# A change to a kernel

A Trainium2 kernel in Tile. Each change is traced through the code before it is run; then its result is given, and at the end why.

## The inputs

From the reference program:

~~~python
D_MODEL = 1024
BATCH = 1
SEQ = 1024
DEPTH = 1
HEAD_DIM = 64
ATTN_GROUPS = ((128, 1), (512, 4), (2048, 16))
ATTN_HEADS_PER_GROUP = 4
ATTN_HEADS = ATTN_HEADS_PER_GROUP * len(ATTN_GROUPS)
ATTN_WIDTH = ATTN_HEADS * HEAD_DIM
BAND_BLOCK = 128
RET_HEADS = 6
RET_QK_DIM = 64
RET_V_DIM = 128
RET_QK_WIDTH = RET_HEADS * RET_QK_DIM
RET_V_WIDTH = RET_HEADS * RET_V_DIM
RET_CHUNK = 128
MEM_LEN = 256
MEM_HEADS = 4
MEM_HEAD_DIM = 128
MEM_WIDTH = MEM_HEADS * MEM_HEAD_DIM
N_BRANCHES = 3
IN_WIDTH = 3 * ATTN_WIDTH + 2 * RET_QK_WIDTH + 2 * RET_V_WIDTH + MEM_WIDTH
D_FF = 2816
CONV_WIDTH = 3
ROPE_THETA = 10000.0
EPS = 1e-6
NEG_INF = -1e30
kernel_name = 'hybrid_dilated_retention_memory_encoder'
_first_inputs = setup_inputs
_narrow_inputs = setup_inputs
~~~

The reference program's inputs, by name, type and shape:

~~~text
x: float32 [1, 1024, 1024]
mem: float32 [1, 256, 1024]
g_mix: float32 [1, 1024]
w_in: float32 [1, 1024, 5120]
w_mem_kv: float32 [1, 1024, 1024]
g_mem: float32 [1, 1024]
ret_decay_fwd: float32 [1, 6]
ret_decay_bwd: float32 [1, 6]
g_ret: float32 [1, 768]
w_proj_attn: float32 [1, 768, 1024]
w_proj_ret: float32 [1, 768, 1024]
w_proj_mem: float32 [1, 512, 1024]
w_gate: float32 [1, 1024, 3072]
b_gate: float32 [1, 3072]
w_out: float32 [1, 1024, 1024]
g_ffn: float32 [1, 1024]
w_up: float32 [1, 1024, 5632]
conv_w: float32 [1, 3, 5632]
conv_b: float32 [1, 5632]
w_down: float32 [1, 2816, 1024]
g_final: float32 [1024]
~~~

## The kernel

This version passes the check below. Parts that the changes do not touch are left out, as marked.

~~~python
from contextlib import ExitStack
import numpy as np
import concourse.bass as bass
import concourse.tile as tile
from concourse import mybir
from concourse.masks import make_identity
from concourse._compat import with_exitstack
F32 = mybir.dt.float32
F32R = mybir.dt.float32r
AF = mybir.ActivationFunctionType
ALU = mybir.AluOpType
AX = mybir.AxisListType
P = 128
D = 1024
S = 1024
KT = D // P
NT = S // P
MEM = 256
DFF = 2816
NEG = -1e30
EPS = 1e-6
AH_W = 768
# ... lines 23 to 28 stand in the diff
    inv = f32(10000.0) ** (-(np.arange(0, 64, 2, dtype=f32) / f32(64)))
    ang = np.arange(S, dtype=f32)[:, None] * inv[None, :].astype(f32)
    cos, sin = np.cos(ang).T.astype(f32), np.sin(ang).T.astype(f32)
    cosT = np.tile(cos, (4, 1))
    sinT = np.concatenate([-sin, sin, -sin, sin], 0)
    i = np.arange(P)[:, None]
    j = np.arange(2 * P)[None, :]
# ... lines 36 to 55 left out
def merge(a, b):
    out, i, j = [], 0, 0
    while i < len(a) or j < len(b):
        if j >= len(b) or (i < len(a) and i * len(b) <= j * len(a)):
            out.append(a[i])
            i += 1
        else:
            out.append(b[j])
            j += 1
    return out
def run(steps):
    for s in steps:
        s()
def tile_chunks(w, blocks):
    return np.stack([
        w[r0:r0 + nr, c0:c0 + n].reshape(nr // P, P, n).transpose(1, 0, 2).reshape(P, -1)
        for r0, nr, c0, n in blocks
    ])
def mixer_blocks():
    r = []
    qkv = lambda j: [("i", 0, D, OFF_QR + P * j, P), ("i", 0, D, OFF_KR + P * j, P),
# ... lines 77 to 89 stand in the diff
    for g in range(DFF // 256 + 1):
        if g < DFF // 256:
            for b in (2 * g, 2 * g + 1):
                r += [("u", 0, D, b * P, P), ("u", 0, D, DFF + b * P, P)]
        if g > 0:
            r += [("d", 256 * (g - 1), 256, 0, 512), ("d", 256 * (g - 1), 256, 512, 512)]
    return r
def col_blocks(w, c0, n):
    return tile_chunks(w, [(0, w.shape[0], c0 + P * i, P) for i in range(n)])
def lay_out(i):
    w_in, kv, up, down = (i[n][0] for n in ("w_in", "w_mem_kv", "w_up", "w_down"))
    pick = {"i": w_in, "m": kv, "u": up, "d": down}
    cols = lambda v: np.asarray(v).reshape(-1, P).T
    f, b = i["ret_decay_fwd"][0], i["ret_decay_bwd"][0]
    top = np.arange(P)[:, None] < 64
    vec = [cols(i["g_mix"]), cols(i["g_mem"]), cols(i["g_ret"]), cols(i["b_gate"]), cols(i["g_ffn"]),
# ... lines 106 to 122 left out
def encoder_block(ctx: ExitStack, tc: tile.TileContext, x, mem, vec, w_mix, w_gate, w_pa, w_pr, w_pm,
                  w_out, w_mlp, g_final, t_rope, t_mask, t_ret, t_zeta, out):
    nc = tc.nc
    PS = bass.MemoryType.PSUM
    out = out[0]
    def pool(name, **kw):
        kw.setdefault("bufs", 1)
        return tc.tile_pool(name=name, reuse_waits="tile", **kw)
    cst = ctx.enter_context(tc.tile_pool(name="cst", bufs=1))
    dram = ctx.enter_context(tc.tile_pool(name="dram", bufs=1, space=bass.MemoryType.DRAM))
    ident = cst.tile([P, P], F32, name="ident")
    make_identity(nc, ident)
    vt = cst.tile([P, 248], F32, name="vec")
    gmix, gmem, gret, bgate, gffn = vt[:, 0:8], vt[:, 8:16], vt[:, 16:22], vt[:, 22:46], vt[:, 46:54]
    cw = [vt[:, 54 + 44 * i:98 + 44 * i] for i in range(3)]
    cb = vt[:, 186:230]
    nhalf = cst.tile([P, 16], F32, name="nhalf")
# ... lines 140 to 145 stand in the diff
        nc.tensor.matmul(o, lh, rl, start=False, stop=False, **kw)
        nc.tensor.matmul(o, ll, rh, start=False, stop=last, **kw)
    def hilo(hi, lo, src):
        nc.scalar.copy(hi, src)
        nc.vector.tensor_sub(lo, src, hi.bitcast(F32))
    class WStream:
        def __init__(self, wp, specs, ahead=2, raw_bufs=3, bufs=3):
            self.wp, self.specs, self.raw_bufs, self.bufs = wp, specs, raw_bufs, bufs
            self.raw, self.done = [], []
            self.i, self.ahead = 0, ahead
        def _load(self):
            src, a, b = self.specs[len(self.raw)]
            t = self.wp.tile([P, a, b], F32, name="wraw", tag="wraw", bufs=self.raw_bufs)
            nc.sync.dma_start(t, src)
            self.raw.append(t)
        def _prep(self):
# ... lines 162 to 164 left out
            _, a, b = self.specs[i]
            h = self.wp.tile([P, a, b], F32R, name="wh", tag="wh", bufs=self.bufs)
            l = self.wp.tile([P, a, b], F32R, name="wl", tag="wl", bufs=self.bufs)
# ... lines 168 to 170 left out
        def preload(self, n):
            while len(self.raw) < n:
                self._load()
        def get(self):
            i = self.i
            self.i += 1
            while len(self.raw) < min(i + 1 + self.ahead, len(self.specs)):
                self._load()
            while len(self.done) < min(i + 2, len(self.specs)):
                self._prep()
            r = self.done[i]
            self.done[i] = None
            return r
    def chunk_spec(w, i, kt):
        return (w[i].rearrange("p (k c) -> p k c", k=kt), kt, w.shape[2] // kt)
    def rstd_of(pl, ssq, n, scale, bufs=2):
        r = pl.tile([P, n], F32, name="rstd", tag="rstd", bufs=bufs)
# ... lines 188 to 204 stand in the diff
    specs = [chunk_spec(w_mix, i, nr // P) for i, (_, _, nr, _, _) in enumerate(mixer_blocks())]
    order = [(1, w_pr, 6), (0, w_pa, 6), (2, w_pm, 4)]
    for bi, wp_, kt in order:
        gt = [chunk_spec(w_gate, bi * KT + c, KT) for c in range(KT)]
        pr = [chunk_spec(wp_, c, kt) for c in range(KT)]
# ... lines 210 to 216 stand in the diff
    rn = ExitStack()
    n_p = rn.enter_context(pool("n_p", side="right"))
    nTh = [n_p.tile([P, S], F32R, name=f"nTh{k}", tag="n", bufs=16) for k in range(KT)]
    nTl = [n_p.tile([P, S], F32R, name=f"nTl{k}", tag="n", bufs=16) for k in range(KT)]
    pm = ExitStack()
    psA = pm.enter_context(pool("psA", space=PS))
    def acc():
        return psA.tile([P, HALF], F32, name="acc", tag="acc", bufs=3)
    psb = {}
    def small_ps(tag):
        return lambda: psb["pool"].tile([P, HALF], F32, name="ps" + tag, tag=tag, bufs=psb["bufs"][tag])
    pss, pst, psu, psy = (small_ps(t) for t in "stuy")
    def attn_psum(st, name, **bufs):
        psb["pool"] = st.enter_context(pool("ps_" + name, space=PS))
        psb["bufs"] = bufs
    pairs = PAIRS
    com = pm.enter_context(pool("com"))
    rope = com.tile([P, 2, S], F32, name="rope")
# ... lines 235 to 262 stand in the diff
        return com.tile([P, 18], F32, name=nm)
    na, zz, acc_ = (sm18(f"ls{i}") for i in range(3))
    ee, z2 = na, na
    nc.vector.tensor_scalar(na, lg, -1.0, None, op0=ALU.mult)
    nc.vector.tensor_tensor(na, na, lg, op=ALU.min)
    nc.scalar.activation(ee, na, AF.Exp)
# ... lines 269 to 274 left out
        nc.vector.tensor_mul(acc_, acc_, z2)
        nc.vector.tensor_scalar(acc_, acc_, 1.0 / m, None, op0=ALU.add)
    nc.vector.tensor_mul(acc_, acc_, zz)
    nc.vector.tensor_scalar(lg, lg, 0.0, None, op0=ALU.min)
    nc.vector.scalar_tensor_tensor(lg, acc_, -2.0, lg, op0=ALU.mult, op1=ALU.add)
    nc.vector.tensor_mul(zeta, zeta, lg[:, 0:12])
# ... lines 281 to 302 stand in the diff
        return t.rearrange("p (r l) -> p r l", r=dil)[:, :, h * n:(h + 1) * n]
    def perm_in(t, dil):
        return t.rearrange("p (l r) -> p r l", r=dil)
    def rotary(dst, dil=1, scale=None):
        def ev(ps, h):
            c = slice(h * HALF, (h + 1) * HALF)
            sw = com.tile([P, HALF], F32, name="sw", tag="sw", bufs=2)
            t = com.tile([P, HALF], F32, name="rt", tag="rt", bufs=1)
            for q in range(4):
                o = q ^ 1
                nc.scalar.copy(sw[q * 32:(q + 1) * 32], ps[o * 32:(o + 1) * 32])
            if scale is None:
                nc.vector.tensor_mul(t, ps, rope[:, 0, c])
                nc.vector.tensor_mul(sw, sw, rope[:, 1, c])
            else:
                nc.vector.scalar_tensor_tensor(t, ps, scale, rope[:, 0, c], op0=ALU.mult, op1=ALU.mult)
                nc.vector.scalar_tensor_tensor(sw, sw, scale, rope[:, 1, c], op0=ALU.mult, op1=ALU.mult)
            nc.vector.tensor_add(perm_out(dst, dil, h), perm_in(t, dil), perm_in(sw, dil))
        return ev
    def copy_T(dst, dil=1):
        def ev(ps, h):
            nc.scalar.copy(perm_out(dst, dil, h), perm_in(ps, dil))
        return ev
    def split_T(hi, lo):
        def ev(ps, h):
            c = slice(h * HALF, (h + 1) * HALF)
            hilo(hi[:, c], lo[:, c], ps)
# ... lines 330 to 342 stand in the diff
                box["w"] = (W.get(), W.get())
            ps = acc()
            for i in range(2):
                t = 2 * t2 + i
                for k in range(KT):
                    wh, wl = box["w"][k // 4]
                    mm3(ps[:, i * 256:(i + 1) * 256], nTh[k][:, t * P:(t + 1) * P], nTl[k][:, t * P:(t + 1) * P],
                        wh[:, k % 4], wl[:, k % 4], k == 0, k == KT - 1)
# ... lines 351 to 357 stand in the diff
            def ev(ps, h):
                if st["g"] is None:
                    st["g"] = st["pool"].tile([P, 2, S], F32, name="g", tag="g", bufs=1)
                nc.scalar.copy(st["g"][:, i, h * HALF:(h + 1) * HALF], ps)
            return ev
        return proj_T(gev(0)) + proj_T(gev(1))
    def attn_ret(j, st, bp):
        loc = {}
        def decays():
            dt = loc["dt"] = bp.tile([P, 2, P], F32, name="dt", tag="dt")
            xi = loc["xi"] = bp.tile([P, 2, 2, P], F32, name="xi", tag="xi")
            for i in range(2):
                h = 2 * j + i
                nc.vector.tensor_scalar(dt[:, i], rett[:, 1], lg[:, 6 + h:7 + h], None, op0=ALU.mult)
                nc.vector.scalar_tensor_tensor(dt[:, i], rett[:, 0], lg[:, h:h + 1], dt[:, i],
# ... lines 373 to 377 left out
            loc["st"] = [bp.tile([P, NT, P], F32, name="stt", tag="st", bufs=2) for _ in range(2)]
# ... lines 379 to 397 left out
        def kv(i, b):
            s_ = loc["st"][i]
# ... lines 400 to 413 left out
        def scan(i):
            s_ = loc["st"][i]
# ... lines 416 to 428 left out
        def chunk(i, b):
# ... lines 430 to 435 left out
            pr = bp.tile([P, 4, P], F32, name="pr", tag="pr", bufs=2)
# ... lines 437 to 455 left out
        def finish(b, i):
            yn = loc["yn"]
            h = 2 * j + i
            pt = pst()
# ... lines 460 to 470 left out
        steps = [decays, lambda: knat(0), lambda: knat(1)]
# ... lines 472 to 477 left out
    DIL = (1, 4, 16)
    def dense_attn(g, s, st):
        st["q"], st["k"] = qk_tile("q"), qk_tile("k")
        st["v"] = com.tile([P, S], F32, name="va", tag="v", bufs=2)
        return (proj_T(rotary(st["q"], DIL[g])) + proj_T(rotary(st["k"], DIL[g]))
                + proj_T(copy_T(st["v"], DIL[g])))
# ... lines 484 to 495 left out
    def attn_dil(g, s, st, ap_, stats):
        loc = {}
# ... lines 498 to 500 left out
        dil = DIL[g]
        def begin():
            loc["V"] = ap_.tile([P, 11, P], F32, name="V", tag="V")
            loc["U"] = ap_.tile([P, S], F32, name="U", tag="U", bufs=4)
# ... lines 505 to 513 left out
        def tile_s(u_):
# ... lines 515 to 521 left out
            for a in range(2):
                q0, k0, _, _ = til[2 * tp + a]
                nc.tensor.matmul(ps[:, a * w:(a + 1) * w], st["q"][r, q0:q0 + P], st["k"][r, k0:k0 + w],
                                 start=True, stop=True)
            for a in range(2):
# ... lines 527 to 529 left out
                nc.vector.tensor_tensor_reduce(out=sm[:, a], in0=ps[:, a * w:(a + 1) * w], in1=mk, scale=-0.125,
                                               scalar=3e38, op0=ALU.add, op1=ALU.min,
                                               accum_out=nm[:, i, t:t + 1])
            for a in range(2):
                t = 2 * tp + a
                nc.scalar.activation(sm[:, a], sm[:, a], AF.Exp, bias=nm[:, i, t:t + 1], scale=-1.0,
                                     accum_out=l[:, i, t:t + 1])
# ... lines 537 to 541 left out
        def tile_o(u_):
# ... lines 543 to 550 left out
            pt = ap_.tile([P, nk, 2, P], F32, name="pt_s", tag="pt_s", bufs=2)
# ... lines 552 to 568 left out
        def tail():
            stats[g] = (loc["U"], loc["nm"], loc["l"])
# ... lines 571 to 575 left out
        steps = [begin] + [lambda b=b: vnat(b) for b in range((len(starts) + 3) // 4)]
        steps += [lambda t=t: second(t) for t in range(-2, 8)] + [tail]
        return steps
    def unperm(dst, u, dil, b):
        nr = dil // 2
        o = dst.rearrange("p (l r) -> p r l", r=dil)[:, b * nr:(b + 1) * nr, :]
        nc.scalar.copy(o, u.rearrange("p (r l) -> p r l", r=nr))
# ... lines 583 to 594 stand in the diff
            for b in range(2):
                W2 = ap_.tile([P, 4, 2, 64], F32, name="lw", tag="sm", bufs=3)
                nc.vector.tensor_copy(W2, loc["lse"][:, g, :, 4 * b:4 * b + 4].rearrange("p h t -> p t h")
                                      [:, :, :, None].to_broadcast([P, 4, 2, 64]))
                ps = pst()
                for a in range(4):
                    t = 4 * b + a
                    nc.tensor.transpose(ps[:, a * P:(a + 1) * P],
                                        W2[:, a].rearrange("p a b -> p (a b)"), ident)
                if DIL[g] == 1:
                    nc.scalar.copy(L[:, b * HALF:(b + 1) * HALF], ps)
                else:
                    unperm(L, ps, DIL[g], b)
            loc["L"].append(L)
        def comb(h):
            c = slice(h * HALF, (h + 1) * HALF)
            L = [t[:, c] for t in loc["L"]]
            m = ap_.tile([P, HALF], F32, name="cm", tag="sm", bufs=3)
            z = ap_.tile([P, HALF], F32, name="cz", tag="sm", bufs=3)
            nc.vector.tensor_tensor(m, L[0], L[1], op=ALU.max)
            nc.vector.tensor_tensor(m, m, L[2], op=ALU.max)
            for g in range(3):
                nc.vector.tensor_sub(L[g], L[g], m)
                nc.scalar.activation(L[g], L[g], AF.Exp)
            nc.vector.tensor_add(z, L[0], L[1])
# ... lines 620 to 675 stand in the diff
            for a in range(2):
                c = slice((2 * b + a) * P, (2 * b + a + 1) * P)
                mm3(pv[:, a], qh[:, c], ql[:, c], kh[:, h], kl[:, h], True, True)
            ml_ = cp.tile([P, 4], F32, name="mxl", tag="mxl", bufs=3)
            mx, l = ml_[:, 0:2], ml_[:, 2:4]
            pr = cp.tile([P, 2, MEM], F32, name="pm", tag="pm", bufs=3)
            nc.vector.tensor_reduce(mx, pv, axis=AX.X, op=ALU.max)
            nc.vector.tensor_scalar(mx, mx, -sc, None, op0=ALU.mult)
            for a in range(2):
                nc.scalar.activation(pr[:, a], pv[:, a], AF.Exp, bias=mx[:, a:a + 1], scale=sc,
                                     accum_out=l[:, a:a + 1])
            nc.vector.reciprocal(l, l)
            for a in range(2):
                nc.vector.tensor_scalar(pr[:, a], pr[:, a], l[:, a:a + 1], None, op0=ALU.mult)
            loc[b] = pr
        def tile_o(b):
            pr = loc.pop(b)
            ps = pst()
            pv = ps.rearrange("p (k t q) -> p k t q", k=2, t=2)
            for a in range(2):
                for k in range(2):
                    nc.tensor.transpose(pv[:, k, a], pr[:, a, k * P:(k + 1) * P], ident)
            ph = cp.tile([P, 2, 2 * P], F32R, name="pth", tag="pth", bufs=2)
            pl = cp.tile([P, 2, 2 * P], F32R, name="ptl", tag="ptl", bufs=2)
            hilo(ph.rearrange("p k c -> p (k c)"), pl.rearrange("p k c -> p (k c)"), ps)
            if b % 2 == 0:
                loc["u"] = psu()
            u = loc["u"]
            c = slice((b % 2) * 256, (b % 2 + 1) * 256)
            d = slice(h * P, (h + 1) * P)
# ... lines 706 to 757 stand in the diff
                box["w"] = W.get()
            wh, wl = box["w"]
            ps = alloc()
# ... lines 761 to 789 stand in the diff
    def accg():
        return psG.tile([P, HALF], F32, name="accg", tag="accg", bufs=8)
    mg_p = ctx.enter_context(pool("mg"))
# ... lines 793 to 798 stand in the diff
        wh, wl = w
        kt = wh.shape[1]
        ps = accg()
        c = slice(h * HALF, (h + 1) * HALF)
        for k in range(kt):
            mm3(ps, wh[:, k], wl[:, k], rh[k][:, c], rl[k][:, c], k == 0, k == kt - 1)
# ... lines 805 to 818 stand in the diff
            yl.append(b)
# ... lines 820 to 831 stand in the diff
            w = W.get()
            sg = sgs.pop((bi, c))
            for h in range(2):
                ps = gemm(w, yh, yl, h)
                cs = slice(h * HALF, (h + 1) * HALF)
                m = mg[c][:, cs]
                if bi == order[0][0]:
                    nc.vector.tensor_mul(m, ps, sg[h])
                else:
                    nc.vector.tensor_mul(sg[h], ps, sg[h])
# ... lines 842 to 851 stand in the diff
    n2_p = ctx.enter_context(pool("n2_p"))
    n2h = [n2_p.tile([P, S], F32R, name=f"n2h{k}", tag="n2", bufs=16) for k in range(KT)]
    n2l = [n2_p.tile([P, S], F32R, name=f"n2l{k}", tag="n2", bufs=16) for k in range(KT)]
    h_p = po.enter_context(pool("h_p"))
    ssq = h_p.tile([P, NT, 4], F32, name="ssq")
    h_t = [mg_p.tile([P, D], F32, name=f"h{t}", tag="mg", bufs=8) for t in range(NT)]
    def pto():
        return psO.tile([P, HALF], F32, name="pto", tag="pto", bufs=2)
    for t in range(NT):
        nc.sync.dma_start(h_t[t], x[t * P:(t + 1) * P, :])
    for c in range(4):
        ws = (W.get(), W.get())
        rs = []
        tiles = {}
        def out_part(t, ks):
            if t not in tiles:
                tiles[t] = psO.tile([P, 256], F32, name="pso", tag="pso", bufs=6)
            for k in ks:
                wh, wl = ws[k // 4]
                mm3(tiles[t], mgh[k][:, t * P:(t + 1) * P], mgl[k][:, t * P:(t + 1) * P], wh[:, k % 4], wl[:, k % 4],
                    k == 0, k == KT - 1)
        for t in range(NT):
            if c == 0 and t % 4 == 0:
                for u in range(t, t + 4):
                    out_part(u, range(KT - 2))
            out_part(t, range(KT - 2, KT) if c == 0 else range(KT))
            ps = tiles.pop(t)
            hc = h_t[t][:, 256 * c:256 * (c + 1)]
            nc.vector.tensor_add(hc, hc, ps)
            junk = h_p.tile([P, 256], mybir.dt.bfloat16, name="junk", tag="junk", bufs=2)
            nc.scalar.activation(junk, hc, AF.Square, accum_out=ssq[:, t, c:c + 1])
# ... lines 883 to 900 stand in the diff
    psF = ctx.enter_context(pool("psF", space=PS))
    f_p = ctx.enter_context(pool("f_p", side="right"))
# ... lines 903 to 916 stand in the diff
                                       op0=ALU.mult, op1=ALU.add)
# ... lines 918 to 930 stand in the diff
            hilo(gh, gl, bb)
            r.append((gh, gl))
        return r
    def mlp_down(g, last):
        ws = (W.get(), W.get())
        for t in range(NT):
            pd = psF.tile([P, S], F32, name="psdl", tag="psup", bufs=3) if last else None
            if last:
                o = f_p.tile([P, D], F32, name="o", tag="cv", bufs=4)
                ssq = f_p.tile([P, 2], F32, name="ssq", tag="ssq", bufs=2)
            for h in range(2):
                wh, wl = ws[h]
                c = slice(h * HALF, (h + 1) * HALF)
                ps = pd[:, c] if last else psF.tile([P, HALF], F32, name="psd", tag="psd", bufs=2)
# ... lines 945 to 969 left out
def kernel(**inputs):
# ... lines 971 to 977 left out
    for name, a in lay_out({n: _np.asarray(v) for n, v in inputs.items()}).items():
        arrays[f"in_{name}_dram"] = a
        args.append(nc.dram_tensor(f"in_{name}_dram", a.shape, _mybir.dt.from_np(a.dtype), kind="ExternalInput").ap())
    for i, (shape, dtype) in enumerate(_OUTS):
        dt = _mybir.dt.from_np(_np.dtype(dtype))
        args.append(nc.dram_tensor(f"out_{i}_dram", shape, dt, kind="ExternalOutput").ap())
# ... lines 984 to 988 left out
~~~

## The check

Each version is built for the chip and then run in the instruction-level simulator with its race detector on. The run must end, and the outputs must be finite and agree with the reference within bounds. A version can fail by a data race, a semaphore race, a deadlock, NaN or inf, wrong values, a read of memory that it has not written, or a refusal by the build. The simulator fills memory that was never written with NaN and refuses most reads of bytes that still belong to an earlier tile. Tile gives a tile its slot at its first write; tiles of one tag take their slots in the order in which the code first writes them, while other ready work may be reordered; a deadlock over slots is found when the kernel is built.

## Change 1, to the kernel above

~~~diff
--- before.py
+++ after.py
@@ -23,6 +23,8 @@
 OFF_QA, OFF_KA, OFF_VA = 0, 768, 1536
 OFF_QR, OFF_KR, OFF_VR, OFF_GR, OFF_QM = 2304, 2688, 3072, 3840, 4608
 HALF = 512
+GA = 3
+GR = (3, 5, 7)
 PAIRS = [(g, s) for s in range(2) for g in range(3)]
 def shape_tables():
     f32 = np.float32
@@ -77,13 +79,12 @@
                      ("i", 0, 512, OFF_VR + 256 * j, 256), ("i", 512, 512, OFF_VR + 256 * j, 256)]
     gate = lambda j: [("i", 0, D, OFF_GR + 256 * j + P * i, P) for i in range(2)]
     dil = lambda g, s: [("i", 0, D, o + 256 * g + P * s, P) for o in (OFF_QA, OFF_KA, OFF_VA)]
+    r += [("m", 0, D, P * h, P) for h in range(4)]
+    r += [("m", 256 * q, 256, 512, 512) for q in range(4)]
+    r += [("i", 0, D, OFF_QM + P * h, P) for h in range(4)]
     r += qkv(0) + qkv(1) + gate(0) + qkv(2) + gate(1) + dil(*PAIRS[0]) + gate(2)
     for g, s in PAIRS[1:]:
         r += dil(g, s)
-    r += [("i", 0, D, OFF_QM + P * h, P) for h in range(2)]
-    r += [("m", 0, D, P * h, P) for h in range(4)]
-    r += [("m", 256 * q, 256, 512, 512) for q in range(4)]
-    r += [("i", 0, D, OFF_QM + P * h, P) for h in range(2, 4)]
     return r
 def mlp_blocks():
     r = []
@@ -140,6 +141,7 @@
     nc.gpsimd.memset(nhalf, -0.5)
     yr_d = dram.tile([768, S], F32, name="yr_d")
     ya_d = dram.tile([768, S], F32, name="ya_d")
+    ym_d = dram.tile([512, S], F32, name="ym_d")
     def mm3(o, lh, ll, rh, rl, first, last, skip=False):
         kw = dict(skip_group_check=True) if skip else {}
         nc.tensor.matmul(o, lh, rh, start=first, stop=False, **kw)
@@ -188,17 +190,20 @@
         nc.vector.tensor_scalar(r, ssq, scale, EPS, op0=ALU.mult, op1=ALU.add)
         nc.gpsimd.tensor_tensor(r, r, nhalf[:, :n], op=ALU.pow)
         return r
-    def norm_rows(pl, xt, xs):
+    def diag_of(pl, r, bufs):
+        dg = pl.tile([P, P], F32, name="dg", tag="dg", bufs=bufs)
+        nc.vector.tensor_scalar(dg, ident, r[:, 0:1], None, op0=ALU.mult)
+        return dg
+    def norm_diag(pl, xt, bufs):
         ssq = pl.tile([P, 1], F32, name="ssq", tag="ssq", bufs=2)
-        nc.scalar.activation(xs, xt, AF.Square, accum_out=ssq)
-        r = rstd_of(pl, ssq, 1, 1.0 / D)
-        nc.vector.tensor_scalar(xs, xt, r[:, 0:1], None, op0=ALU.mult)
-    def to_T(alloc, rows, gain, k, dsth, dstl, kr=None):
+        junk = pl.tile([P, D], mybir.dt.bfloat16, name="junk", tag="junk", bufs=1)
+        nc.scalar.activation(junk, xt, AF.Square, accum_out=ssq)
+        return diag_of(pl, rstd_of(pl, ssq, 1, 1.0 / D), bufs)
+    def to_T(alloc, rows, diags, gain, k, dsth, dstl):
         n = len(rows) * P
         pt = alloc()
-        kr = k if kr is None else kr
-        for i, r in enumerate(rows):
-            nc.tensor.transpose(pt[:, i * P:(i + 1) * P], r[:, kr * P:(kr + 1) * P], ident)
+        for i, (r, dg) in enumerate(zip(rows, diags)):
+            nc.tensor.matmul(pt[:, i * P:(i + 1) * P], r[:, k * P:(k + 1) * P], dg, start=True, stop=True)
         nc.scalar.activation(dsth, pt[:, :n], AF.Copy, scale=gain[:, k:k + 1])
         nc.vector.scalar_tensor_tensor(dstl, pt[:, :n], gain[:, k:k + 1], dsth.bitcast(F32),
                                        op0=ALU.mult, op1=ALU.subtract)
@@ -210,7 +215,7 @@
         if bi == 2:
             specs += gt + pr
         else:
-            specs += gt[:2] + [q for c in range(KT) for q in [pr[c]] + gt[c + 2:c + 3]]
+            specs += gt[:GA] + [q for c in range(KT) for q in [pr[c]] + gt[c + GA:c + GA + 1]]
     specs += [chunk_spec(w_out, i, 4) for i in range(8)]
     specs += [chunk_spec(w_mlp, i, nr // P) for i, (_, _, nr, _, _) in enumerate(mlp_blocks())]
     W = WStream(ctx.enter_context(pool("w_p")), specs)
@@ -235,28 +240,57 @@
     mask = com.tile([P, 7, P], F32, name="mask")
     rett = com.tile([P, 4, P], F32, name="rett")
     zeta = com.tile([P, 12], F32, name="zeta")
-    bp_s = ExitStack()
-    attn_psum(bp_s, "ret", s=2, t=1, u=1, y=1)
-    with pool("xin") as xp:
-        xt = [xp.tile([P, D], F32, name=f"x{t}", tag="x", bufs=8) for t in range(NT)]
-        xs = []
-        for t in range(NT):
-            nc.sync.dma_start(xt[t], x[t * P:(t + 1) * P, :])
-            if t == 0:
-                nc.sync.dma_start(vt, vec)
-            if t == 1 or t == 3:
-                W.preload((t + 1) // 2)
-        for d_, s_ in ((rope, t_rope), (rett, t_ret), (zeta, t_zeta), (mask, t_mask)):
-            nc.sync.dma_start(d_, s_)
-        for t in range(NT):
-            b = xp.tile([P, D], F32, name=f"xs{t}", tag="xs", bufs=4)
-            norm_rows(com, xt[t], b)
-            xs.append(b)
-            if t % 2 == 1:
-                c = slice((t - 1) * P, (t + 1) * P)
-                for k in range(KT):
-                    to_T((pst, pss, psu, pss, psy)[k % 5], xs, gmix, k, nTh[k][:, c], nTl[k][:, c])
-                xs = []
+    cm_s = ExitStack()
+    attn_psum(cm_s, "crs", s=2, t=2, u=1)
+    ck = cm_s.enter_context(pool("km"))
+    kmr = [ck.tile([P, 4, MEM], F32R, name="km" + t, tag="km" + t) for t in "hl"]
+    vmr = [ck.tile([P, 2, HALF], F32R, name="vm" + t, tag="vm" + t) for t in "hl"]
+    xs_ = ExitStack()
+    xp = xs_.enter_context(pool("xin"))
+    mt = [xp.tile([P, D], F32, name=f"mem{t}", tag="x", bufs=6) for t in range(MEM // P)]
+    xt = [xp.tile([P, D], F32, name=f"x{t}", tag="x", bufs=6) for t in range(NT)]
+    for t in range(2):
+        nc.sync.dma_start(mt[t], mem[t * P:(t + 1) * P, :])
+        if t == 0:
+            nc.sync.dma_start(vt, vec)
+    for t in range(NT):
+        if t < 6 and t % 2 == 0:
+            W.preload(t // 2 + 1)
+        nc.sync.dma_start(xt[t], x[t * P:(t + 1) * P, :])
+    for d_, s_ in ((rope, t_rope), (rett, t_ret), (zeta, t_zeta), (mask, t_mask)):
+        nc.sync.dma_start(d_, s_)
+    mh = xp.tile([P, KT, MEM], F32R, name="mh", tag="mh")
+    ml = xp.tile([P, KT, MEM], F32R, name="ml", tag="ml")
+    dg = [norm_diag(xp, m, 4) for m in mt]
+    for k in range(KT):
+        to_T((pst, pss, psu, pst, pss)[k % 5], mt, dg, gmem, k, mh[:, k], ml[:, k])
+    def km_part(h):
+        wh, wl = W.get()
+        ps = acc()
+        for k in range(KT):
+            mm3(ps[:, :MEM], wh[:, k], wl[:, k], mh[:, k], ml[:, k], k == 0, k == KT - 1)
+        hilo(kmr[0][:, h], kmr[1][:, h], ps[:, :MEM])
+    vps = []
+    def vm_part(q):
+        wh, wl = W.get()
+        if q == 0:
+            vps.extend([acc(), acc()])
+        for t in range(2):
+            for k in range(2):
+                kk = 2 * q + k
+                mm3(vps[t], mh[:, kk, t * P:(t + 1) * P], ml[:, kk, t * P:(t + 1) * P],
+                    wh[:, k], wl[:, k], kk == 0, kk == KT - 1)
+            if q == 3:
+                hilo(vmr[0][:, t], vmr[1][:, t], vps[t])
+    for t in range(0, NT, 2):
+        km_part(t // 2)
+        dg = [norm_diag(xp, a, 4) for a in xt[t:t + 2]]
+        c = slice(t * P, (t + 2) * P)
+        for k in range(KT):
+            to_T((pst, pss, psu, pst, pss)[k % 5], xt[t:t + 2], dg, gmix, k, nTh[k][:, c], nTl[k][:, c])
+    for q in range(4):
+        vm_part(q)
+    xs_.close()
     lg = com.tile([P, 18], F32, name="lg")
     nc.vector.tensor_copy(lg, vt[:, 230:248])
     def sm18(nm):
@@ -281,22 +315,18 @@
     nc.scalar.activation(zeta, zeta, AF.Exp)
     gcd = com.tile([P, 6], F32, name="gcd")
     nc.scalar.activation(gcd, lg[:, 12:18], AF.Exp, scale=float(P))
-    def proj_T(evac, parts=1):
+    def proj_T(evac):
         box = {}
-        def half(h, i, n):
-            if "w" not in box:
+        def half(h):
+            if h == 0:
                 box["w"] = W.get()
-            if i == 0:
-                box["ps"] = acc()
             wh, wl = box["w"]
-            ps = box["ps"]
-            w = HALF // n
-            c = slice(h * HALF + i * w, h * HALF + (i + 1) * w)
+            ps = acc()
+            c = slice(h * HALF, (h + 1) * HALF)
             for k in range(KT):
-                mm3(ps[:, i * w:(i + 1) * w], wh[:, k], wl[:, k], nTh[k][:, c], nTl[k][:, c], k == 0, k == KT - 1)
-            if i == n - 1:
-                evac(ps, h)
-        return [lambda i=i: half(0, i, parts) for i in range(parts)] + [lambda: half(1, 0, 1)]
+                mm3(ps, wh[:, k], wl[:, k], nTh[k][:, c], nTl[k][:, c], k == 0, k == KT - 1)
+            evac(ps, h)
+        return [lambda: half(0), lambda: half(1)]
     def perm_out(t, dil, h):
         L = S // dil
         n = HALF // dil
@@ -330,13 +360,13 @@
         return ev
     def qk_tile(tag, dt=F32):
         return com.tile([P, S], dt, name=tag, tag=tag, bufs=2)
-    def dense_ret(j, st):
+    def dense_ret_qk(j, st):
         st["q"], st["k"] = qk_tile("q"), qk_tile("k")
+        a, b = proj_T(rotary(st["q"])), proj_T(rotary(st["k"], scale=0.125))
+        return [q for p in zip(a, b) for q in p]
+    def dense_ret_v(j, st):
         st["v"] = [com.tile([P, NT, P], F32, name="v0", tag="v", bufs=2),
                    st["pool"].tile([P, NT, P], F32, name="v1", tag="v1", bufs=2)]
-        n = 2 if j == 0 else 1
-        a, b = proj_T(rotary(st["q"]), n), proj_T(rotary(st["k"], scale=0.125), n)
-        steps = [q for p in zip(a, b) for q in p]
         box = {}
         def vpart(t2):
             if t2 == 0:
@@ -351,7 +381,7 @@
             for i in range(2):
                 nc.scalar.copy(st["v"][i][:, 2 * t2:2 * t2 + 2, :],
                                ps.rearrange("p (a i b) -> p a i b", a=2, i=2)[:, :, i])
-        return steps + [lambda t2=t2: vpart(t2) for t2 in range(4)]
+        return [lambda t2=t2: vpart(t2) for t2 in range(4)]
     def dense_ret_gate(st):
         st["g"] = None
         def gev(i):
@@ -583,12 +613,13 @@
     def combine(s, stats, ap_):
         loc = {}
         def lse():
+            loc["st"] = dict(stats)
             loc["lse"] = ap_.tile([P, 3, 2, 8], F32, name="lse", tag="lse")
             for g in range(3):
-                nc.vector.tensor_copy(loc["lse"][:, g], stats[g][2])
+                nc.vector.tensor_copy(loc["lse"][:, g], loc["st"][g][2])
             nc.scalar.activation(loc["lse"], loc["lse"], AF.Ln)
             for g in range(3):
-                nc.vector.tensor_sub(loc["lse"][:, g], loc["lse"][:, g], stats[g][1])
+                nc.vector.tensor_sub(loc["lse"][:, g], loc["lse"][:, g], loc["st"][g][1])
             loc["L"] = []
         def bcast(g):
             L = ap_.tile([P, S], F32, name="L", tag="L", bufs=3)
@@ -620,56 +651,19 @@
             nc.vector.tensor_add(z, z, L[2])
             nc.vector.reciprocal(z, z)
             for g in range(3):
-                U = stats[g][0]
+                U = loc["st"][g][0]
                 nc.vector.tensor_mul(L[g], L[g], z)
                 nc.vector.tensor_mul(U[:, c], U[:, c], L[g])
         def store():
             for g in range(3):
                 k = 2 * g + s
-                nc.gpsimd.dma_start(ya_d[k * P:(k + 1) * P, :], stats[g][0])
+                nc.gpsimd.dma_start(ya_d[k * P:(k + 1) * P, :], loc["st"][g][0])
         return [lse] + [lambda g=g: bcast(g) for g in range(3)] + [lambda: comb(0), lambda: comb(1), store]
-    def mem_norm(ap_, st):
-        rows = []
-        for t in range(2):
-            a = ap_.tile([P, D], F32, name="ma", tag="L", bufs=3)
-            nc.sync.dma_start(a, mem[t * P:(t + 1) * P, :])
-            ssq = com.tile([P, 1], F32, name="ssq", tag="ssq", bufs=2)
-            junk = com.tile([P, D], mybir.dt.bfloat16, name="junk", tag="rt")
-            nc.scalar.activation(junk, a, AF.Square, accum_out=ssq)
-            r = rstd_of(com, ssq, 1, 1.0 / D)
-            nc.vector.tensor_scalar(a, a, r[:, 0:1], None, op0=ALU.mult)
-            rows.append(a)
-        st["mh"] = ap_.tile([P, KT, MEM], F32R, name="mh", tag="mh")
-        st["ml"] = ap_.tile([P, KT, MEM], F32R, name="ml", tag="ml")
-        for k in range(KT):
-            to_T(pst, rows, gmem, k, st["mh"][:, k], st["ml"][:, k])
-    def mem_kv(st):
-        def km(h):
-            if h == 0:
-                st["km"] = com.tile([P, 4, MEM], F32, name="km", tag="v", bufs=2)
-                st["vm"] = com.tile([P, 2, HALF], F32, name="vm", tag="v", bufs=2)
-            wh, wl = W.get()
-            ps = acc()
-            for k in range(KT):
-                mm3(ps[:, :MEM], wh[:, k], wl[:, k], st["mh"][:, k], st["ml"][:, k], k == 0, k == KT - 1)
-            nc.scalar.copy(st["km"][:, h], ps[:, :MEM])
-        def vm(q):
-            wh, wl = W.get()
-            if q == 0:
-                st["vps"] = [acc(), acc()]
-            for t in range(2):
-                for k in range(2):
-                    kk = 2 * q + k
-                    mm3(st["vps"][t], st["mh"][:, kk, t * P:(t + 1) * P], st["ml"][:, kk, t * P:(t + 1) * P],
-                        wh[:, k], wl[:, k], kk == 0, kk == KT - 1)
-                if q == 3:
-                    nc.scalar.copy(st["vm"][:, t], st["vps"][t])
-        return [lambda h=h: km(h) for h in range(4)], [lambda q=q: vm(q) for q in range(4)]
-    def attn_mem(h, st, cp, ym):
+    def attn_mem(h, qm, cp):
         loc = {}
         sc = float(P) ** -0.5
-        qh, ql = st["qm"][h]
-        (kh, kl), (vh, vl) = st["kmr"], st["vmr"]
+        qh, ql = qm
+        (kh, kl), (vh, vl) = kmr, vmr
         def tile_s(b):
             ps = pss()
             pv = ps.rearrange("p (t m) -> p t m", t=2)
@@ -706,52 +700,12 @@
             for k in range(2):
                 mm3(u[:, c], vh[:, k, d], vl[:, k, d], ph[:, k], pl[:, k], k == 0, k == 1)
             if b % 2 == 1:
-                nc.scalar.copy(ym[h][:, (b // 2) * HALF:(b // 2 + 1) * HALF], u)
+                o = cp.tile([P, HALF], F32, name="ymo", tag="ymo", bufs=2)
+                nc.scalar.copy(o, u)
+                nc.gpsimd.dma_start(ym_d[d, (b // 2) * HALF:(b // 2 + 1) * HALF], o)
         return ([lambda: tile_s(0), lambda: tile_s(1)]
                 + [lambda b=b: (tile_o(b), tile_s(b + 2) if b + 2 < 4 else None) for b in range(4)])
-    bp = bp_s.enter_context(pool("ret"))
-    rst = [{"pool": bp} for _ in range(3)]
-    ast = [dict() for _ in pairs]
-    run(dense_ret(0, rst[0]))
-    carry = []
-    for j in range(3):
-        de = dense_ret(j + 1, rst[j + 1]) if j < 2 else dense_attn(*pairs[0], ast[0])
-        de = de + dense_ret_gate(rst[j])
-        main, late = attn_ret(j, rst[j], bp)
-        run(merge(de, carry + main))
-        carry = late
-    run(carry)
-    bp_s.close()
-    ap_s = ExitStack()
-    attn_psum(ap_s, "dil", s=2, t=2, u=1)
-    ap_ = ap_s.enter_context(pool("dil"))
-    stats = {}
-    carry = []
-    cm_ = {}
-    for i, (g, s) in enumerate(pairs):
-        at = carry + attn_dil(g, s, ast[i], ap_, stats)
-        carry = []
-        if i + 1 < len(pairs):
-            de = dense_attn(*pairs[i + 1], ast[i + 1])
-            if i == 1:
-                de = de + [lambda: mem_norm(ap_, cm_)]
-        else:
-            cm_["qm"] = {h: (qk_tile("q", F32R), qk_tile("k", F32R)) for h in range(2)}
-            km_steps, vm_steps = mem_kv(cm_)
-            de = []
-            for h in range(2):
-                de += proj_T(split_T(*cm_["qm"][h]))
-            de += km_steps
-        run(merge(de, at))
-        if g == 2:
-            carry = combine(s, dict(stats), ap_)
-    run(merge(vm_steps, carry))
-    ap_s.close()
-    ym_s = ExitStack()
-    ym_p = ym_s.enter_context(pool("ym_p", side="right"))
-    ym = [ym_p.tile([P, S], F32, name=f"ym{h}", tag="ym", bufs=4) for h in range(4)]
-    sg_p = ym_s.enter_context(pool("sg_p", side="right"))
-    def gate_steps(bi, c, sgs, alloc, tiles=None):
+    def gate_steps(bi, c, sgs, alloc, tiles=None, act=AF.Sigmoid):
         box = {}
         def half(h):
             if h == 0:
@@ -761,29 +715,56 @@
             cs = slice(h * HALF, (h + 1) * HALF)
             for k in range(KT):
                 mm3(ps, wh[:, k], wl[:, k], nTh[k][:, cs], nTl[k][:, cs], k == 0, k == KT - 1)
-            sg = (sg_p.tile([P, HALF], F32, name="sg", tag="sg", bufs=4) if tiles is None
+            sg = (sg_p.tile([P, HALF], F32, name="sg", tag="sg", bufs=2 * GA) if tiles is None
                   else tiles[:, cs])
-            nc.scalar.activation(sg, ps, AF.Sigmoid, bias=bgate[:, bi * KT + c:bi * KT + c + 1])
+            nc.scalar.activation(sg, ps, act, bias=bgate[:, bi * KT + c:bi * KT + c + 1])
             sgs.setdefault((bi, c), []).append(sg)
         return [lambda: half(0), lambda: half(1)]
-    cp_s = ExitStack()
-    attn_psum(cp_s, "crs", s=2, t=2, u=1)
-    cp = cp_s.enter_context(pool("crs"))
-    for n, (a, b) in (("km", (4, MEM)), ("vm", (2, HALF))):
-        cm_[n + "r"] = [cp.tile([P, a, b], F32R, name=n + t, tag=n + t) for t in "hl"]
-        hilo(*cm_[n + "r"], cm_[n])
-    cm_["qm"][2] = [cp.tile([P, S], F32R, name="qm" + t, tag="qm" + t) for t in "hl"]
+    cp = cm_s.enter_context(pool("crs"))
+    qms = [(qk_tile("q", F32R), qk_tile("k", F32R)) if h < 2 else
+           [cp.tile([P, S], F32R, name="qm" + t, tag="qm" + t, bufs=2) for t in "hl"] for h in range(4)]
+    for h in range(2):
+        run(proj_T(split_T(*qms[h])))
+    rst = [dict() for _ in range(3)]
+    ast = [dict() for _ in pairs]
+    de = proj_T(split_T(*qms[2])) + proj_T(split_T(*qms[3])) + dense_ret_qk(0, rst[0])
+    at = [q for h in range(4) for q in attn_mem(h, qms[h], cp)]
+    run(merge(de, at))
+    cm_s.close()
+    bp_s = ExitStack()
+    attn_psum(bp_s, "ret", s=2, t=1, u=1, y=1)
+    bp = bp_s.enter_context(pool("ret"))
+    for r in rst:
+        r["pool"] = bp
+    run(dense_ret_v(0, rst[0]))
+    carry = []
+    for j in range(3):
+        de = (dense_ret_qk(j + 1, rst[j + 1]) + dense_ret_v(j + 1, rst[j + 1]) if j < 2
+              else dense_attn(*pairs[0], ast[0]))
+        de = de + dense_ret_gate(rst[j])
+        main, late = attn_ret(j, rst[j], bp)
+        run(merge(de, carry + main))
+        carry = late
+    run(carry)
+    bp_s.close()
     sgs = {}
-    for h in range(4):
-        if h == 0:
-            de = proj_T(split_T(*cm_["qm"][2]))
-        elif h == 1:
-            cm_["qm"][3] = (qk_tile("q", F32R), qk_tile("k", F32R))
-            de = proj_T(split_T(*cm_["qm"][3]))
+    sg_s = ExitStack()
+    sg_p = sg_s.enter_context(pool("sg_p", side="right"))
+    ap_s = ExitStack()
+    attn_psum(ap_s, "dil", s=2, t=2, u=1)
+    ap_ = ap_s.enter_context(pool("dil"))
+    stats = {}
+    carry = []
+    for i, (g, s) in enumerate(pairs):
+        at = carry + attn_dil(g, s, ast[i], ap_, stats)
+        carry = combine(s, stats, ap_) if g == 2 else []
+        if i + 1 < len(pairs):
+            de = dense_attn(*pairs[i + 1], ast[i + 1])
         else:
-            de = gate_steps(order[0][0], h - 2, sgs, acc)
-        run(merge(de, attn_mem(h, cm_, cp, ym)))
-    cp_s.close()
+            at += carry
+            de = [q for c in range(GA) for q in gate_steps(order[0][0], c, sgs, acc, act=AF.Identity)]
+        run(merge(de, at))
+    ap_s.close()
     pm.close()
     pg = ExitStack()
     psG = pg.enter_context(pool("psG", space=PS))
@@ -793,6 +774,10 @@
     mg = [mg_p.tile([P, S], F32, name=f"mg{c}", tag="mg", bufs=8) for c in range(KT)]
     gs = ExitStack()
     y_p = gs.enter_context(pool("y_p"))
+    gm_p = gs.enter_context(pool("gm_p"))
+    for ts in sgs.values():
+        for t in ts:
+            nc.scalar.activation(t, t, AF.Sigmoid)
     def y_tile(tag):
         return y_p.tile([P, S], F32R, name=tag, tag=tag, bufs=6)
     def gemm(w, rh, rl, h):
@@ -805,14 +790,11 @@
         return ps
     mgh = mgl = None
     for bi, _, kt in order:
-        yd = {0: ya_d, 1: yr_d, 2: None}[bi]
+        yd = {0: ya_d, 1: yr_d, 2: ym_d}[bi]
         yh, yl = [], []
         for k in range(kt):
-            if yd is not None:
-                r = W.wp.tile([P, S], F32, name="yraw", tag="wraw", bufs=3)
-                nc.sync.dma_start(r, yd[k * P:(k + 1) * P, :])
-            else:
-                r = ym[k]
+            r = W.wp.tile([P, S], F32, name="yraw", tag="wraw", bufs=3)
+            nc.sync.dma_start(r, yd[k * P:(k + 1) * P, :])
             a, b = y_tile("yh"), y_tile("yl")
             hilo(a, b, r)
             yh.append(a)
@@ -820,12 +802,12 @@
         if bi == 2:
             for c in range(KT):
                 t = (y_p.tile([P, S], F32, name="sgc", tag="yh" if c < 2 else "yl", bufs=6) if c < 4
-                     else ym_p.tile([P, S], F32, name="sgc", tag="ym", bufs=4))
+                     else gm_p.tile([P, S], F32, name="sgc", tag="gm", bufs=4))
                 run(gate_steps(bi, c, sgs, accg, t))
             mgh = [n_p.tile([P, S], F32R, name=f"mgh{k}", tag="n", bufs=16) for k in range(KT)]
             mgl = [n_p.tile([P, S], F32R, name=f"mgl{k}", tag="n", bufs=16) for k in range(KT)]
         else:
-            for c in range(2):
+            for c in range(GA):
                 if (bi, c) not in sgs:
                     run(gate_steps(bi, c, sgs, accg))
         for c in range(KT):
@@ -842,10 +824,10 @@
                     nc.vector.tensor_add(m, m, sg[h])
                 if bi == 2:
                     hilo(mgh[c][:, cs], mgl[c][:, cs], m)
-            if bi != 2 and c + 2 < KT:
-                run(gate_steps(bi, c + 2, sgs, accg))
+            if bi != 2 and c + GA < KT:
+                run(gate_steps(bi, c + GA, sgs, accg))
     gs.close()
-    ym_s.close()
+    sg_s.close()
     pg.close()
     po = ExitStack()
     psO = po.enter_context(pool("psO", space=PS))
@@ -883,18 +865,11 @@
             if c == 3:
                 r = h_p.tile([P, 1], F32, name="hss", tag="hss", bufs=2)
                 nc.vector.tensor_reduce(r, ssq[:, t], axis=AX.X, op=ALU.add)
-                rs.append(rstd_of(h_p, r, 1, 1.0 / D, bufs=5))
-                if t % 2 == 1:
-                    s_ = slice((t - 1) * P, (t + 1) * P)
-                    for q in range(2):
-                        rows = []
-                        for i in range(2):
-                            b = h_p.tile([P, HALF], F32, name="hs", tag="hs", bufs=4)
-                            nc.vector.tensor_scalar(b, h_t[t - 1 + i][:, q * HALF:(q + 1) * HALF], rs[i][:, 0:1],
-                                                    None, op0=ALU.mult)
-                            rows.append(b)
-                        for k in range(4 * q, 4 * q + 4):
-                            to_T(pto, rows, gffn, k, n2h[k][:, s_], n2l[k][:, s_], k - 4 * q)
+                rs.append(diag_of(h_p, rstd_of(h_p, r, 1, 1.0 / D), 5))
+                if t in GR:
+                    s_ = slice((t + 1 - len(rs)) * P, (t + 1) * P)
+                    for k in range(KT):
+                        to_T(pto, h_t[t + 1 - len(rs):t + 1], rs, gffn, k, n2h[k][:, s_], n2l[k][:, s_])
                     rs = []
     rn.close()
     po.close()
@@ -903,14 +878,12 @@
     NB = DFF // P
     gfin = f_p.tile([P, D], F32, name="gfin")
     nc.gpsimd.dma_start(gfin, bass.AP(tensor=g_final.tensor, offset=g_final.offset, ap=[[0, P], [1, D]]))
-    def up_conv(col):
-        w = W.get()
+    def up_half(ps, w, h):
         wh, wl = w
-        ps = psF.tile([P, S], F32, name="psup", tag="psup", bufs=3)
-        for h in range(2):
-            c = slice(h * HALF, (h + 1) * HALF)
-            for k in range(KT):
-                mm3(ps[:, c], wh[:, k], wl[:, k], n2h[k][:, c], n2l[k][:, c], k == 0, k == KT - 1)
+        c = slice(h * HALF, (h + 1) * HALF)
+        for k in range(KT):
+            mm3(ps[:, c], wh[:, k], wl[:, k], n2h[k][:, c], n2l[k][:, c], k == 0, k == KT - 1)
+    def conv(col, ps):
         t = f_p.tile([P, S], F32, name="cv", tag="cv", bufs=4)
         nc.scalar.activation(t, ps, AF.Identity, bias=cb[:, col:col + 1], scale=cw[1][:, col:col + 1])
         nc.vector.scalar_tensor_tensor(t[:, 1:S], ps[:, 0:S - 1], cw[0][:, col:col + 1], t[:, 1:S],
@@ -918,13 +891,35 @@
         nc.vector.scalar_tensor_tensor(t[:, 0:S - 1], ps[:, 1:S], cw[2][:, col:col + 1], t[:, 0:S - 1],
                                        op0=ALU.mult, op1=ALU.add)
         return t
+    def up_pair(b):
+        cols = (b, NB + b)
+        pss_, ws = [], []
+        def start(i):
+            ws.append(W.get())
+            pss_.append(psF.tile([P, S], F32, name="psup", tag="psup", bufs=3))
+        if b == 0:
+            for h in range(2):
+                for i in range(2):
+                    if h == 0:
+                        start(i)
+                    up_half(pss_[i], ws[i], h)
+            return [conv(cols[i], pss_[i]) for i in range(2)]
+        r = []
+        for i in range(2):
+            start(i)
+            for h in range(2):
+                up_half(pss_[i], ws[i], h)
+            r.append(conv(cols[i], pss_[i]))
+            if i == 0:
+                nc.scalar.activation(r[0], r[0], AF.Silu)
+        return r
     def mlp_up(gI):
         r = []
         for i in range(2):
             b = 2 * gI + i
-            a = up_conv(b)
-            nc.scalar.activation(a, a, AF.Silu)
-            bb = up_conv(NB + b)
+            a, bb = up_pair(b)
+            if b == 0:
+                nc.scalar.activation(a, a, AF.Silu)
             nc.vector.tensor_mul(bb, a, bb)
             gh = f_p.tile([P, S], F32R, name="gh", tag="gh", bufs=4)
             gl = f_p.tile([P, S], F32R, name="gl", tag="gl", bufs=4)
~~~

### Trace

1. Hunks in order.
 - Constants `GA`, `GR` are added.
 - `mixer_blocks` moves the memory chunks to the front.
 - `ym_d` is added in DRAM.
 - `norm_rows` becomes `norm_diag`/`diag_of`, and `to_T` multiplies by a diagonal.
 - The gate spec order uses `GA`.
 - The prologue gets pools `km` and `xin` (tag "x" bufs 6, `mh`, `ml`, `dg`, `junk`), with PSUM s=2, t=2, u=1.
 - `proj_T` loses `parts`, and `dense_ret` is split in two.
 - `combine` copies `stats` late.
 - `attn_mem` stores through `ymo` to `ym_d`.
 - The phases are reordered: memory, retention, dilated.
 - `sg` goes from bufs 4 to `2 * GA`, and the right-side `sg_p` opens earlier.
 - `gm_p` replaces `ym_p`.
 - The output norm uses groups `GR`, and the MLP up step becomes `up_pair`.

2. Weight stream order.
 - The specs begin with 4 K blocks, 4 V quarters and 4 query blocks, then `qkv(0)`.
 - Consumption: `km_part(t // 2)` at t=0,2,4,6 takes 0-3 and `vm_part` takes 4-7. `run(proj_T(split_T(*qms[h])))` takes 8 and 9, and the merged `de` takes 10 and 11.
 - The zip in `dense_ret_qk(0)` takes q then k, and `dense_ret_v(0)` takes two V chunks.
 - The loop takes qkv(1), gate(0), qkv(2), gate(1), dil(0,0), gate(2), which matches the list.
 - Gates: `gt[:GA]` is three chunks, consumed in the last dilated pass for branch 1. Then come `pr[c]` and gate c+3 alternately, up to c=4. The orders agree.

3. Does the prologue's sync queue lock?
 - Six "x" slots take mt0, mt1 and x0-x3. x4 and x5 wait for the memory transposes, which need only mt, vt, ident and nhalf. x6 and x7 wait for x0 and x1, released by the t=0 trip.
 - That trip runs `km_part(0)`, whose `get` needs raws 0-2, all preloaded before x6. Raw 3 is queued behind x7, but t=0 does not need it. No cycle forms.

4. Is the diagonal transpose legal and right?
 - `matmul(pt, r[:, k...], dg)` gives r.T @ diag(rstd), the scaled transpose. Both operands are F32 in SBUF, and each 128-column result lies inside one bank.
 - `diag_of` writes `dg` from `ident` and `r`. Four slots hold the pairs at t and t+2.
 - In the output norm, `GR` gives groups of 4, 2 and 2 rows. The first fills 512 columns, exactly one bank, and five diagonals suffice for four held. Tile derives the waits from these accesses.

5. PSUM counts: `acc` 3 plus 2+2+1 is 8 banks. In `ret` it is 3+2+1+1+1 = 8. `vps` holds two of three `acc` banks across the quarters, and nothing else asks for one there.

6. Could `combine` take the wrong `stats`?
 - For s=0, the carry stands before `attn_dil(0,1)` in `at`, and `lse` copies the dict before the new `tail` writes stats[0].
 - For s=1, `at += carry` puts `lse` after the last `tail`. The names resolve to the right tiles.

7. Early gates write `ps + b` with Identity. After `gm_p` opens, `nc.scalar.activation(t, t, AF.Sigmoid)` converts all six tiles before the first `sg[h]` multiply. The later gates use Sigmoid by default. Values agree.

8. Prologue SBUF space in bytes per partition.
 - cst: 512+992+64 = 1568. w_p: three tags × 3 × 4096 = 36864. n_p: 16 × 4096 = 65536.
 - com, from printed tiles: rope 8192, mask 3584, rett 2048, small tiles padded about 480, sw 4096, rt 2048, q/k/v 24576, giving 45024.
 - km: 16384. xin: 24576+16384+2048+2048+128 = 45184.
 - The sum is 210560. The Trainium skill's SBUF page gives 224 KiB less 16 KiB of descriptor scratch, about 208 KiB, or 212992. This fits by about 2,300.

9. Space in the merge phase, where `sg_p` grew. `pm.close()` has released com and psA, and `ap_s` is closed. Still open:
 - cst 1568, w_p 36864 and n_p 65536 (closed only by `rn.close()` later): 103968.
 - sg_p: `[P, HALF]` F32 is 2048, times `2 * GA` = 6: 12288. It closes at `sg_s.close()`, after `gs.close()`.
 - mg: 8 × 4096 = 32768.
 - y_p: tags yh and yl, 6 × 4096 each: 49152.
 - gm_p: 4 × 4096 = 16384.
 - Total: 103968+12288+32768+49152+16384 = 214560, or 209.5 KiB.
 This exceeds 212992 by 1568 bytes.

10. Could any of those pools be smaller or closed?
 - Branch 1 has kt=6, so `yh` and `yl` use six slots each. The three early gates fill all six `sg` slots. `nTh`/`nTl` are still read by the gates, and `mgh`/`mgl` later reuse tag "n". `gm` takes c=4..7. Every count is in use.
 - The former version had sg_p at 8192 and ym_p at 16384: 210464 in the same phase.
 - Its output phase held 103968+32768+65536 plus h_p (128+1024+64+160+8192), or 211840. Both lie below about 208 KiB, so the passing code agrees with that limit.

11. Other phases.
 - crs: 148992+16384 plus cp (16384+6144+8192+4096+small) is about 200.3 thousand bytes.
 - dil: drops mh/ml (16384) and gains sg_p (12288).
 - Output phase: drops hs (8192) and adds 2560 for `dg`.
 Only the merge phase grows beyond the limit.

12. The MLP: `up_pair(0)` interleaves halves with two `psup` tiles of three, and its chunk order remains b, NB+b. For b=0, `Silu` is applied once in `mlp_up`; otherwise it is applied once inside `up_pair`. The values hold.

13. Weighing: order, values and slot cycles close on the printed lines. The merge phase asks for 214560 bytes per partition against about 212992, certain on every schedule and met while the kernel is built. The remaining doubt is the exact usable size, since the skill gives it as approximate. The forecast is a refusal for lack of SBUF space when the merge pools are placed.

Verdict before the run: the build refuses it (chance of passing: 27 in 100).

### Result

The version was refused by the build.

~~~text
ValueError: Not enough space for pool "gm_p" with 16 kb per partition, max_allocated=0 in MemoryType.SB. There was 14.3125 kb per partition left
  Pool allocated at kernel.py:777
  line 980, in kernel: encoder_block(tc, *args)
~~~

## Trying a fix

Step 9 found this fault: `gm_p` asks for 16384 bytes and 14.3125 KiB, or 14656, are left, so 1728 are missing where the step had 1568. Its six `sg` halves stand unused in branch 2, so one of the `gm` gates can live there.

~~~diff
--- before.py
+++ after.py
@@ -803,5 +803,5 @@
             for c in range(KT):
                 t = (y_p.tile([P, S], F32, name="sgc", tag="yh" if c < 2 else "yl", bufs=6) if c < 4
-                     else gm_p.tile([P, S], F32, name="sgc", tag="gm", bufs=4))
+                     else gm_p.tile([P, S], F32, name="sgc", tag="gm", bufs=3) if c < 7 else None)
                 run(gate_steps(bi, c, sgs, accg, t))
             mgh = [n_p.tile([P, S], F32R, name=f"mgh{k}", tag="n", bufs=16) for k in range(KT)]
~~~

`gm_p` now needs 12288 bytes of the 14656 left. Gates 4 to 6 use its three slots, and gate 7 takes the `tiles is None` path into two of six `sg` slots, whose branch 0 readers all precede it and whose pool outlives the gates. The output phase totals about 206 thousand bytes, so it should fit. The main risk is a second fault in the large reordering that the build error hid. Chance of passing: 78 in 100.

The patched version passed the check.

The run confirms that three `gm` slots fit and that the reordered kernel passes; the patched version was not run on a chip. The patch cures the fault and keeps the whole change. It gives up a fresh slot for gate 7, whose halves must wait for the readers of earlier `sg` tiles. In the cause, "Its six `sg` halves" reads as `gm_p`'s: they belong to `sg_p`.

## Why change 1 failed

The pools open together must fit in one partition. The limit comes from the Trainium skill's SBUF size table, 224 KiB less 16 KiB of scratch, and the build enforces it when it places a pool. Before the change, `sg_p` with `bufs=4` took 8192 bytes, so the same 16384 bytes fitted as `ym_p`; with `bufs=2 * GA` it takes 4096 more.

On a chip. The build refuses this version, so no program exists and nothing reaches a chip.

The trace in hindsight. Step 9 decided it, by adding the pools open in the merge phase. Step 10 is false where it answers whether a pool could be smaller with "Every count is in use": by the gates of branch 2 the other two branches' gates have been consumed, so the six `sg_p` slots are free, and the patched version puts gate 7 in two of them and cuts `gm_p` to three tiles. One figure in step 9 is off: "exceeds 212992 by 1568 bytes"; the message gives 1728. No printed line explains the 160 bytes between them; uncounted bytes or a slightly different limit would do it. The result settles the doubt of step 13 about the usable size: the shortage is real. Steps 8 and 11 judged the earlier pools to fit, and the build did reach `gm_p`. The trace named no second fault, and the patched version's pass shows none.

To carry over. When a change adds or enlarges a pool, raises the `bufs` of a tag, or keeps a pool open longer, add up in bytes per partition every pool open at the same time, in each phase in which that pool is open, and compare with about 208 KiB. A pool that merely replaces another of equal size can be the one that no longer fits.
